# A change to a kernel

A Trainium2 kernel in raw Bass for eight cores. Each change is traced through the code before it is run; then its result is given, and at the end why.

## The reference

~~~python
import jax, jax.numpy as jnp
from jax import lax
import numpy as np
D_MODEL = 1024
BATCH = 4
SEQ = 4096
DEPTH = 1
DEC_BATCH = 16
DEC_SEQ = 16
PAST_LEN = 2048
CHUNK = 64
D_MIX = D_MODEL
D_POOL = D_MIX // 2
D_CONV = D_MIX - D_POOL
POOL_WINDOWS = (2, 4, 8, 16)
N_POOL_GROUPS = len(POOL_WINDOWS)
POOL_GROUP = D_POOL // N_POOL_GROUPS
POOL_STATE = max(POOL_WINDOWS) - 1
N_CONV_HEADS = 8
CONV_WIDTH = 3
CONV_STATE = CONV_WIDTH - 1
D_IN = D_POOL + 3 * D_CONV
N_MEM = 256
N_XHEADS = 4
XHEAD_DIM = D_MODEL // N_XHEADS
D_FF = 4 * D_MODEL
EPS = 1e-6
kernel_name = 'hybrid_pool_conv_stream_encoder_step'
def rmsnorm(x, g):
    x32 = x.astype(jnp.float32)
    y = x32 * lax.rsqrt(jnp.mean(jnp.square(x32), axis=-1, keepdims=True) + EPS)
    return (y * g.astype(jnp.float32)).astype(x.dtype)
def group_rmsnorm(y, g, n_groups):
    b, t, d = y.shape
    y32 = y.astype(jnp.float32).reshape(b, t, n_groups, d // n_groups)
    y32 = y32 * lax.rsqrt(jnp.mean(jnp.square(y32), axis=-1, keepdims=True) + EPS)
    return (y32.reshape(b, t, d) * g.astype(jnp.float32)).astype(y.dtype)
def pool_mix(u_ext, start_pos, w_pool, pool_scale):
    b, l, _ = u_ext.shape
    t = l - POOL_STATE
    u32 = u_ext.astype(jnp.float32)
    cs = jnp.cumsum(jnp.pad(u32, ((0, 0), (1, 0), (0, 0))), axis=1)
    pos = start_pos + jnp.arange(t, dtype=jnp.int32)
    lo = POOL_STATE + 1
    outs = []
    for gi, w in enumerate(POOL_WINDOWS):
        sl = slice(gi * POOL_GROUP, (gi + 1) * POOL_GROUP)
        win_sum = cs[:, lo:lo + t, sl] - cs[:, lo - w:lo - w + t, sl]
        cnt = jnp.minimum(pos + 1, w).astype(jnp.float32)[None, :, None]
        outs.append(win_sum / cnt - u32[:, POOL_STATE:, sl])
    pooled = jnp.stack(outs, axis=2)
    mapped = jnp.einsum('btgc,gcd->btgd', pooled, w_pool.astype(jnp.float32))
    return (mapped.reshape(b, t, D_POOL) * pool_scale.astype(jnp.float32)).astype(u_ext.dtype)
def conv_mix(bg, cg, h, conv_prev, w_conv):
    v = cg * h
    v_ext = jnp.concatenate([conv_prev.astype(v.dtype), v], axis=1)
    t = v.shape[1]
    z = sum(w_conv[k] * v_ext[:, k:k + t] for k in range(CONV_WIDTH))
    return bg * z, v_ext[:, -CONV_STATE:]
def memory_kv(mem, g_mem, w_k, w_v):
    m = rmsnorm(mem, g_mem)
    k = jnp.einsum('bmd,dhe->bmhe', m, w_k)
    v = jnp.einsum('bmd,dhe->bmhe', m, w_v)
    return k, v
def cross_attn(xn, mem_k, mem_v, w_q, w_co):
    q = jnp.einsum('btd,dhe->bthe', xn, w_q)
    s = jnp.einsum('bthe,bmhe->bhtm', q, mem_k).astype(jnp.float32) * (XHEAD_DIM ** -0.5)
    p = jax.nn.softmax(s, axis=-1).astype(mem_v.dtype)
    o = jnp.einsum('bhtm,bmhe->bthe', p, mem_v)
    return jnp.einsum('bthe,hed->btd', o, w_co)
def encoder_layer(x, pool_prev, conv_prev, start_pos, mem_k, mem_v,
                  g_mix_pre, w_in, w_pool, pool_scale, w_conv, g_pool_out, g_conv_out, w_out,
                  g_mix_post, g_x_pre, w_q, w_co, g_x_post, g_ff_pre, w_up, w_down, g_ff_post):
    xn = rmsnorm(x, g_mix_pre)
    proj = xn @ w_in
    u, bg, cg, h = jnp.split(proj, [D_POOL, D_POOL + D_CONV, D_POOL + 2 * D_CONV], axis=-1)
    u_ext = jnp.concatenate([pool_prev.astype(u.dtype), u], axis=1)
    y_pool = pool_mix(u_ext, start_pos, w_pool, pool_scale)
    y_conv, conv_state = conv_mix(bg, cg, h, conv_prev, w_conv)
    merged = jnp.concatenate([group_rmsnorm(y_pool, g_pool_out, N_POOL_GROUPS),
                              group_rmsnorm(y_conv, g_conv_out, N_CONV_HEADS)], axis=-1)
    x = x + rmsnorm(merged @ w_out, g_mix_post)
    x = x + rmsnorm(cross_attn(rmsnorm(x, g_x_pre), mem_k, mem_v, w_q, w_co), g_x_post)
    hid = jnp.square(jax.nn.relu(rmsnorm(x, g_ff_pre) @ w_up))
    x = x + rmsnorm(hid @ w_down, g_ff_post)
    return x, u_ext[:, -POOL_STATE:], conv_state
def setup_inputs(seed: int = 0) -> dict:
    key = jax.random.key(seed)
    ks = iter(jax.random.split(key, 40))
    def nrm(shape, scale):
        return jax.random.normal(next(ks), shape, jnp.float32) * scale
    def gain(shape):
        return 1.0 + nrm(shape, 0.05)
    L = DEPTH
    return {
        'x_prompt': nrm((BATCH, SEQ, D_MODEL), 1.0),
        'x_sample': nrm((DEC_BATCH, DEC_SEQ, D_MODEL), 1.0),
        'state_pool': nrm((L, DEC_BATCH, POOL_STATE, D_POOL), 1.0),
        'state_conv': nrm((L, DEC_BATCH, CONV_STATE, D_CONV), 1.0),
        'cache_mem_k': nrm((L, DEC_BATCH, N_MEM, N_XHEADS, XHEAD_DIM), 1.0),
        'cache_mem_v': nrm((L, DEC_BATCH, N_MEM, N_XHEADS, XHEAD_DIM), 1.0),
        'mem_prompt': nrm((BATCH, N_MEM, D_MODEL), 1.0),
        'g_mix_pre': gain((L, D_MODEL)),
        'w_in': nrm((L, D_MODEL, D_IN), D_MODEL ** -0.5),
        'w_pool': nrm((L, N_POOL_GROUPS, POOL_GROUP, POOL_GROUP), POOL_GROUP ** -0.5),
        'pool_scale': 0.5 + nrm((L, D_POOL), 0.1),
        'w_conv': nrm((L, CONV_WIDTH, D_CONV), CONV_WIDTH ** -0.5),
        'g_pool_out': gain((L, D_POOL)),
        'g_conv_out': gain((L, D_CONV)),
        'w_out': nrm((L, D_MIX, D_MODEL), D_MIX ** -0.5),
        'g_mix_post': gain((L, D_MODEL)),
        'g_mem': gain((L, D_MODEL)),
        'w_k': nrm((L, D_MODEL, N_XHEADS, XHEAD_DIM), D_MODEL ** -0.5),
        'w_v': nrm((L, D_MODEL, N_XHEADS, XHEAD_DIM), D_MODEL ** -0.5),
        'g_x_pre': gain((L, D_MODEL)),
        'w_q': nrm((L, D_MODEL, N_XHEADS, XHEAD_DIM), D_MODEL ** -0.5),
        'w_co': nrm((L, N_XHEADS, XHEAD_DIM, D_MODEL), D_MODEL ** -0.5),
        'g_x_post': gain((L, D_MODEL)),
        'g_ff_pre': gain((L, D_MODEL)),
        'w_up': nrm((L, D_MODEL, D_FF), D_MODEL ** -0.5),
        'w_down': nrm((L, D_FF, D_MODEL), D_FF ** -0.5),
        'g_ff_post': gain((L, D_MODEL)),
    }
def reference(x_prompt, x_sample, state_pool, state_conv, cache_mem_k, cache_mem_v, mem_prompt,
              g_mix_pre, w_in, w_pool, pool_scale, w_conv, g_pool_out, g_conv_out, w_out,
              g_mix_post, g_mem, w_k, w_v, g_x_pre, w_q, w_co, g_x_post,
              g_ff_pre, w_up, w_down, g_ff_post):
    yp, ys = x_prompt, x_sample
    bp = x_prompt.shape[0]
    pool_p, conv_p, mk_p, mv_p, pool_s, conv_s = [], [], [], [], [], []
    for l in range(DEPTH):
        lw = (g_mix_pre[l], w_in[l], w_pool[l], pool_scale[l], w_conv[l], g_pool_out[l],
              g_conv_out[l], w_out[l], g_mix_post[l], g_x_pre[l], w_q[l], w_co[l], g_x_post[l],
              g_ff_pre[l], w_up[l], w_down[l], g_ff_post[l])
        mk, mv = memory_kv(mem_prompt, g_mem[l], w_k[l], w_v[l])
        zero_pool = jnp.zeros((bp, POOL_STATE, D_POOL), yp.dtype)
        zero_conv = jnp.zeros((bp, CONV_STATE, D_CONV), yp.dtype)
        yp, sp, cp = encoder_layer(yp, zero_pool, zero_conv, 0, mk, mv, *lw)
        ys, ss, cs = encoder_layer(ys, state_pool[l], state_conv[l], PAST_LEN,
                                   cache_mem_k[l], cache_mem_v[l], *lw)
        pool_p.append(sp); conv_p.append(cp); mk_p.append(mk); mv_p.append(mv)
        pool_s.append(ss); conv_s.append(cs)
    return (yp, ys, jnp.stack(pool_p), jnp.stack(conv_p), jnp.stack(mk_p), jnp.stack(mv_p),
            jnp.stack(pool_s), jnp.stack(conv_s))
~~~

## The kernel

This version passes the check below. Parts that the changes do not touch are left out, as marked.

~~~python
import numpy as np
import concourse.bass as bass
import concourse.mybir as mybir
from concourse.bass_utils import run_bass_kernel_spmd
F32 = mybir.dt.float32
BF16 = mybir.dt.bfloat16
AF = mybir.ActivationFunctionType
ALU = mybir.AluOpType
_ESZ = {F32: 4, BF16: 2, mybir.dt.int32: 4, mybir.dt.uint8: 1}
def _esz(dt):
    return _ESZ[dt]
def ap_rects(ap):
    t = ap.tensor
    name = t.name
    esz = _esz(ap.dtype)
    a = list(ap.ap)
    off = int(ap.offset)
    space = str(t.space)
    if "DRAM" in space.upper() or "HBM" in space.upper():
        lo = off
        hi = off
        for st, cnt in a:
# ... lines 23 to 52 left out
        lo = c0
        hi = c0
# ... lines 55 to 65 left out
    for lo, hi in rs:
# ... lines 67 to 71 left out
def _ov(r, q):
    return r[0] < q[1] and q[0] < r[1] and r[2] < q[3] and q[2] < r[3]
def _covers(big, small):
    return big[0] <= small[0] and big[1] >= small[1] and big[2] <= small[2] and big[3] >= small[3]
# ... lines 76 to 78 left out
    def __init__(self, eng, fn, is_dma, name):
        self.eng = eng
        self.fn = fn
        self.is_dma = is_dma
        self.deps = {}
        self.needs_signal = False
        self.sigval = None
        self.sem = None
        self.semval = None
        self.name = name
# ... lines 89 to 106 left out
    def __init__(self, rect, writer, readers):
        self.rect = rect
        self.writer = writer
        self.readers = readers
class Prog:
    ENGS = ["pe", "act", "dve", "pool", "sp"]
    def __init__(self, nc, n_dma_sems=None):
        self.nc = nc
        self.ops = {e: [] for e in self.ENGS}
        self.state = {}
        self.n_dma_sems = n_dma_sems or {"sp": 20, "pool": 10, "act": 6}
        self.dma_rr = {e: 0 for e in self.ENGS}
        self.dma_last = {}
    def add(self, eng, fn, reads=(), writes=(), dma=False, name=""):
        op = Op(eng, fn, dma, name)
        op.idx = len(self.ops[eng])
        self.ops[eng].append(op)
        rkey = ("dma", id(op)) if dma else eng
        for ap in reads:
            tn, rects = ap_rects(ap)
            recs = self.state.setdefault(tn, [])
            for rect in rects:
                for rec in recs:
                    if _ov(rec.rect, rect):
                        if rec.writer is not None and rec.writer is not op:
                            op.deps.setdefault(rec.writer, "raw")
                            if op.deps[rec.writer] != "raw":
                                op.deps[rec.writer] = "raw"
                        rec.readers = [q for q in rec.readers if q[0] != rkey or not _covers(rect, q[1])]
                        rec.readers.append((rkey, rect, op))
        for ap in writes:
            tn, rects = ap_rects(ap)
            recs = self.state.setdefault(tn, [])
            for rect in rects:
                keep = []
                for rec in recs:
                    if _ov(rec.rect, rect):
                        if rec.writer is not None and rec.writer is not op:
                            op.deps.setdefault(rec.writer, "war")
                        for _, rr, rd in rec.readers:
                            if rd is not op and _ov(rr, rect):
                                op.deps.setdefault(rd, "war")
                        for piece in _minus(rec.rect, rect):
                            keep.append(Rec(piece, rec.writer, [q for q in rec.readers if _ov(q[1], piece)]))
                        continue
                    keep.append(rec)
                keep.append(Rec(rect, op, []))
                recs[:] = keep
        if dma:
            n = self.n_dma_sems[eng]
            slot = self.dma_rr[eng] % n
            self.dma_rr[eng] += 1
            prev = self.dma_last.get((eng, slot))
            op.sem = (eng, slot)
            op.semval = 16 if prev is None else prev.semval + 16
            if prev is not None:
                op.deps.setdefault(prev, "war")
            self.dma_last[(eng, slot)] = op
        return op
    def emit(self, final_wait_eng="sp"):
# ... lines 167 to 191 left out
        for e in ("pe", "act", "dve", "pool"):
            esem[e] = stack.enter_context(nc.semaphore("s_" + e))
        dsem = {}
        for e, n in self.n_dma_sems.items():
            for s in range(n):
                if (e, s) in self.dma_last:
                    dsem[(e, s)] = stack.enter_context(nc.semaphore("d_%s_%d" % (e, s)))
        def run(e, eng):
            seen = {}
            for op in self.ops[e]:
# ... lines 202 to 218 left out
                if op.is_dma:
                    ins.then_inc(dsem[op.sem], 16)
                elif op.needs_signal:
                    ins.then_inc(esem[e], 1)
            if e == final_wait_eng:
# ... lines 224 to 227 left out
        with nc.Block() as block:
            @block.tensor
            def _(eng):
                run("pe", eng)
            @block.scalar
            def _(eng):
                run("act", eng)
            @block.vector
            def _(eng):
                run("dve", eng)
            @block.gpsimd
            def _(eng):
                run("pool", eng)
            @block.sync
            def _(eng):
                run("sp", eng)
        stack.close()
    def stats(self):
        return {e: len(self.ops[e]) for e in self.ENGS}
NCORES = 8
D = 1024
TP = 2048
EPS = 1e-6
RING = 6
XH = 16
NB = 8
XW = 16 + NB * 128 + 32
MW = NB * 128 + 32
UW = 16 + NB * 128 + 64
VW = 2 + NB * 128 + 36
U_TILES = [[(0, 272), (272, 528), (528, 784), (784, 1072)], [(16, 528), (528, 1040)]]
A_TILES = [[(14, 368), (368, 720), (720, 1072)], [(16, 528), (528, 1040)]]
P_TILES = [[(0, 528), (528, 1072)], [(16, 528), (528, 1040)]]
P_AT = [(12, 16), (4, 8)]
MAP_AT = [[[(1, 8), (1, 9), (1, 10), (1, 11)], [(2, 3), (2, 5), (2, 7), (2, 9)], [(2, 11), (3, 0), (3, 2), (3, 4)]],
          [[(1, 4), (1, 5), (1, 6), (1, 7)], [(2, 2), (2, 3), (2, 4), (2, 5)]]]
F_TILES = [[(16, 368), (368, 720), (720, 1072)], [(16, 528), (528, 1040)]]
Q_TILES = [F_TILES[0], [(16, 400), (400, 784), (784, 1040)]]
SMP = "s"
def _blocks():
    out = []
    for g in range(2):
        out += [("w_in", 0, 0), ("w_in", 0, 2), ("w_in", 0, 3), ("w_in", 0, 1), ("w_out", 0, 0), ("w_out", 0, 1)]
        out += [("w_q", 0, 0), ("w_q", 0, 1)]
        if g == 0:
            out += [("w_k", 0, 0), ("w_k", 0, 1), ("w_v", 0, 0), ("w_v", 0, 1)]
            out += [("w_co", 0, 0), ("w_co", 0, 1)]
        else:
            out += [("vw", 0, 0), ("vw", 0, 1)]
        out += [("w_up", 0, c) for c in range(8)]
        out += [("w_down", q, h) for h in range(2) for q in range(4)]
    return out
def build_program():
    nc = bass.Bass("TRN2", target_bir_lowering=False)
    P = Prog(nc, n_dma_sems={"sp": 24, "pool": 12, "act": 2})
    def din(name, shape, dt=F32):
        return nc.dram_tensor(name, list(shape), dt, kind="ExternalInput")
    def dout(name, shape, dt=F32):
        return nc.dram_tensor(name, list(shape), dt, kind="ExternalOutput")
    xp = din("xp", [TP, D]); xh = din("xh", [XH, D]); xsm = din("xsm", [32, D])
    spool = din("spool", [2, 15, 512]); sconv = din("sconv", [2, 2, 512])
    ck = din("ck", [2, 256, D]); cv = din("cv", [2, 256, D]); mem = din("mem", [256, D])
    invc = din("invc", [128, 64]); pvec = din("pvec", [128, 24]); ident = din("ident", [128, 128])
    gnames = ["g_mix_pre", "g_mix_post", "g_x_pre", "g_x_post", "g_ff_pre", "g_ff_post", "g_mem"]
    gd = {n: din(n, [1, D]) for n in gnames}
    gcol = din("gcol", [128, 32])
    wd = {"w_in": din("w_in", [D, 2048]), "w_out": din("w_out", [D, D]), "w_k": din("w_k", [D, D]),
          "w_v": din("w_v", [D, D]), "w_q": din("w_q", [D, D]), "w_co": din("w_co", [D, D]),
# ... lines 296 to 301 left out
    kvsc = nc.dram_tensor("kvsc", [128, 2048], BF16, kind="Internal")
    vwsc = nc.dram_tensor("vwsc", [2, 128, 4096], BF16, kind="Internal")
    def sb(name, shape, dt=F32):
        return nc.alloc_sbuf_tensor(name, list(shape), dt)
    X = sb("X", [128, (NB + 1) * D])
# ... lines 307 to 309 left out
    un = sb("un", [128, 16896])
# ... lines 311 to 313 left out
    idf = sb("idf", [128, 128]); idb = sb("idb", [128, 128], BF16)
    ones = sb("ones", [128, 128], BF16); bd64 = sb("bd64", [128, 128], BF16)
    epsb = sb("epsb", [128, 1])
    gcs = sb("gcs", [128, 32]); pvt = sb("pvt", [128, 24]); psg = sb("psg", [128, 4])
# ... lines 318 to 320 left out
    psel = sb("psel", [128, 544])
    hu = sb("hu", [128, 64]); hv = sb("hv", [128, 8])
    psum = nc.alloc_psum_tensor("psum", [128, 4096], F32)
# ... lines 324 to 328 left out
    def uf(off, n):
        return un[:, off // 4: off // 4 + n]
    def ub(off, n):
        return unb[:, off // 2: off // 2 + n]
    lru = [0] * 8
# ... lines 334 to 336 left out
    def pick(ids):
        i = min(ids, key=lambda k: lru[k])
        lru_n[0] += 1
        lru[i] = lru_n[0]
        return i
    def bank():
        i = pick(bset[0])
        return psum[:, i * 512:(i + 1) * 512]
    def tbank():
        i = pick(tset[0])
        return psum[:, i * 512:(i + 1) * 512], psumb[:, i * 1024:(i + 1) * 1024]
    def pair():
        i = min((0, 2, 4), key=lambda k: max(lru[k], lru[k + 1]))
        lru_n[0] += 1
        lru[i] = lru[i + 1] = lru_n[0]
        return psum[:, i * 512:(i + 2) * 512]
    def mm(out, lhsT, rhs, start, stop):
        P.add("pe", lambda e: e.matmul(out, lhsT=lhsT, rhs=rhs, start=start, stop=stop),
              reads=[lhsT, rhs], writes=[out])
    def tr(out, in_, idn):
        P.add("pe", lambda e: e.transpose(out=out, in_=in_, identity=idn), reads=[in_, idn], writes=[out])
    def act(out, in_, func, scale=1.0, bias=None, accum=None):
        rd = [in_]
# ... lines 360 to 369 left out
        P.add("act", lambda e: e.activation(out=out, in_=in_, func=func, scale=scale, **kw), reads=rd, writes=wr)
    def tt(out, in0, in1, op):
        P.add("dve", lambda e: e.tensor_tensor(out=out, in0=in0, in1=in1, op=op), reads=[in0, in1], writes=[out])
    def ts(out, in0, s1, op0):
        rd = [in0] + ([] if isinstance(s1, float) else [s1])
        P.add("dve", lambda e: e.tensor_scalar(out=out, in0=in0, scalar1=s1, scalar2=None, op0=op0),
              reads=rd, writes=[out])
    def stt(out, in0, scalar, in1, op0, op1):
        rd = [in0, in1] + ([] if isinstance(scalar, float) else [scalar])
        P.add("dve", lambda e: e.scalar_tensor_tensor(out=out, in0=in0, scalar=scalar, in1=in1, op0=op0, op1=op1),
              reads=rd, writes=[out])
    def vcopy(out, in_):
        P.add("dve", lambda e: e.tensor_copy(out=out, in_=in_), reads=[in_], writes=[out])
    def vrecip(out, in_):
        P.add("dve", lambda e: e.reciprocal(out=out, in_=in_), reads=[in_], writes=[out])
    def vnegmax(out, in_):
        P.add("dve", lambda e: e.tensor_reduce(out=out, in_=in_, axis=mybir.AxisListType.X, op=ALU.max, negate=True),
              reads=[in_], writes=[out])
    def vmemset(ap, v):
        P.add("dve", lambda e: e.memset(ap, v), writes=[ap])
    def dma(q, out, in_, rd=True, wr=True):
        P.add(q, lambda e: e.dma_start(out=out, in_=in_), reads=[in_] if rd else [], writes=[out] if wr else [],
              dma=True)
# ... lines 393 to 395 left out
    due = []
    def later(n, fn):
        order[0] += 1
        due.append((now[0] + n + (0 if inside[0] else 1), order[0], fn))
    def tick():
        now[0] += 1
        inside[0] = True
        while True:
            ready = [d for d in due if d[0] <= now[0]]
            if not ready:
                break
            d = min(ready, key=lambda r: r[0:2])
            due.remove(d)
            d[2]()
        inside[0] = False
    def drain():
        while due:
            tick()
    seq = _blocks()
    class Stream:
        def __init__(self):
            self.issued = 0
            self.pos = 0
            self.avail = list(range(RING))
            self.slot_of = {}
            self.held = []
        def view(self, i):
            return ring[self.slot_of[i]][:, :].rearrange("p (kc n) -> p kc n", kc=8)
        def load_first(self):
            wn, r, c = seq[0]
            self.slot_of[0] = self.avail.pop(0)
            dst = self.view(0)
            for k in range(2):
                src = wd[wn][r * 1024 + k * 512:r * 1024 + (k + 1) * 512, c * 512:(c + 1) * 512].rearrange(
                    "(kc p) n -> p kc n", p=128)
                d = dst[:, k * 4:(k + 1) * 4, :]
                P.add("pool", lambda e, src=src, d=d: e.dma_start(out=d, in_=src), reads=[halo] if k == 0 else [],
                      writes=[d], dma=True)
            self.issued = 1
            return dst[:, 0:4, :]
        def load(self, after=None):
            while self.issued < len(seq) and self.avail:
                wn, r, c = seq[self.issued]
                self.slot_of[self.issued] = self.avail.pop(0)
                if wn == "vw":
                    dma("pool", ring[self.slot_of[self.issued]][:, :], vwsc[c])
                    self.issued += 1
                    continue
                src = wd[wn][r * 1024:(r + 1) * 1024, c * 512:(c + 1) * 512].rearrange("(kc p) n -> p kc n", p=128)
                dst = self.view(self.issued)
                P.add("pool", lambda e, src=src, dst=dst: e.dma_start(out=dst, in_=src),
                      reads=[] if after is None else [after], writes=[dst], dma=True)
                self.issued += 1
        def next(self):
            i = self.pos
            self.pos += 1
            self.held.append(i)
            return self.view(i)
        def keep(self, k=0):
            return self.slot_of[self.held.pop(k)]
        def give(self, slot):
            self.avail.append(slot)
            self.load()
        def free(self, k=0):
            i = self.held.pop(k)
            self.avail.append(self.slot_of[i])
            self.load()
    stream = Stream()
    def rows(blk):
        return 32 if blk == SMP else 128
    def xcol(blk):
        return 16 + NB * 128 if blk == SMP else 16 + 128 * blk
    def Xs(blk):
        k = NB if blk == SMP else blk
        return X[0:rows(blk), k * D:(k + 1) * D]
    def stat(k, j, r):
        return st[0:r, k * 8 + j:k * 8 + j + 1]
    def skey(blk):
        return NB if blk == SMP else blk
    def rstd(ss, t, o, n):
        act(t, ss, AF.Ln, scale=1.0 / n, bias=epsb[0:t.shape[0], 0:1])
        act(o, t, AF.Exp, scale=-0.5)
    xs_rr = [0]
    def pre_a(Xap, r, key, on_act=False, xs=None):
        if xs is None:
            k = xs_rr[0] % 2
            xs_rr[0] += 1
            xs = xsb[0:r, k * D:(k + 1) * D]
        act(xs, Xap, AF.Square, accum=stat(key, 3, r))
        rstd(stat(key, 3, r), stat(key, 4, r), stat(key, 5, r), D)
        if on_act:
            act(xs, Xap, AF.Copy, scale=stat(key, 5, r))
        else:
            ts(xs, Xap, stat(key, 5, r), ALU.mult)
        return xs
    def turn_rows(xs, r):
        tb = tbank()[1]
        for c in range(8):
            tr(tb[:, c * 128:c * 128 + r], xs[:, c * 128:(c + 1) * 128], idb[0:r, 0:r])
        return tb
    def pre_b(xs, r, gi, dst3):
        gain_out(turn_rows(xs, r), r, gi, dst3)
    def gain_out(tb, r, gi, dst3):
        src = tb.rearrange("p (c t) -> p c t", c=8)[:, :, 0:r]
        gb = gcs[:, gi * 8:(gi + 1) * 8].unsqueeze(2).to_broadcast([128, 8, r])
        tt(dst3, src, gb, ALU.mult)
    xT3 = xT[:, :].rearrange("p (c t) -> p c t", c=8)
    mg3 = mg[:, 0:8 * MW].rearrange("p (c t) -> p c t", c=8)
    def proj(w, jj, lo, hi):
        out = bank()[:, 0:hi - lo]
        for kc in range(8):
            mm(out, w[:, kc, jj * 128:(jj + 1) * 128], xT3[:, kc, lo:hi], kc == 0, kc == 7)
        return out
    WCO = lambda k, cc: pvt[:, 4 + k * 4 + cc: 5 + k * 4 + cc]
    GCO = lambda cc: pvt[:, 20 + cc:21 + cc]
    def load_gp(n):
        dma("sp", gp[:, :], gd[n][0:1, :].broadcast_to([128, D]), rd=False)
    U_OFF = 0
    V_OFF = 4 * UW * 4
    P_OFF = V_OFF + 4 * VW * 4
    S_OFF = P_OFF + 4 * MW * 2
    SW = [592, 528]
    sA_OFF = S_OFF
    sB_OFF = [sA_OFF + 16 * w for w in SW]
    SQ_OFF = [sB_OFF[g] + 12 * SW[g] for g in range(2)]
    RF_OFF = [o + 3072 for o in SQ_OFF]
    U3 = uf(U_OFF, 4 * UW).rearrange("p (g t) -> p g t", g=4)
    V3 = uf(V_OFF, 4 * VW).rearrange("p (g t) -> p g t", g=4)
    Z3 = uf(U_OFF, 4 * MW).rearrange("p (g t) -> p g t", g=4)
    PL3 = ub(P_OFF, 4 * MW).rearrange("p (g t) -> p g t", g=4)
    US = lambda g, lo, hi: U3[:, g, 16 + NB * 128:UW].rearrange("p (b c) -> p b c", b=2)[:, :, lo:hi]
    VS = lambda g, lo, hi: V3[:, g, 2 + NB * 128:VW].rearrange("p (b c) -> p b c", b=2)[:, :, lo:hi]
    PEND = 16 + NB * 128
    def b2(ap):
        return ap.rearrange("p (b c) -> p b c", b=2)
    def ev_u(g, ps, lo, hi, on_dve):
        h1 = min(hi, PEND)
        if on_dve:
            vcopy(U3[:, g, lo:h1], ps[:, 0:h1 - lo])
        else:
            act(U3[:, g, lo:h1], ps[:, 0:h1 - lo], AF.Copy)
        if hi > PEND:
            act(US(g, 16, 32), b2(ps[:, PEND - lo:hi - lo]), AF.Copy)
    def ev_C(cc, ps, lo, hi):
        l1 = max(lo, 14)
        h1 = min(hi, PEND)
        act(V3[:, cc, l1 - 14:h1 - 14], ps[:, l1 - lo:h1 - lo], AF.Copy)
        if hi > PEND:
            act(VS(cc, 2, 18), b2(ps[:, PEND - lo:hi - lo]), AF.Copy)
    def ev_h(cc, ps, lo, hi):
        l1 = max(lo, 14)
        h1 = min(hi, PEND)
        v = V3[:, cc, l1 - 14:h1 - 14]
        tt(v, ps[:, l1 - lo:h1 - lo], v, ALU.mult)
        if hi > PEND:
            v = VS(cc, 2, 18)
            tt(v, b2(ps[:, PEND - lo:hi - lo]), v, ALU.mult)
    def pool_ops(grp, lo, hi):
        l1 = max(lo, 16)
        h1 = UW if hi > PEND else hi
        W = h1 - l1 + 16
        sA = uf(sA_OFF, 4 * W).rearrange("p (g t) -> p g t", g=4)
        sB = uf(sB_OFF[grp], 3 * W).rearrange("p (g t) -> p g t", g=3)
        u = U3[:, :, l1 - 16:h1]
        p1 = min(hi, PEND)
        n = p1 - l1
        cur = (sA[:, 0, :], sB[:, 0, :], sA[:, 2, :], sB[:, 2, :])
        def fin(g):
            w = 2 << g
            if grp == 0 and lo == 0:
                tt(cur[g][:, 16:32], cur[g][:, 16:32], invcs[:, g * 16:(g + 1) * 16], ALU.mult)
            stt(PL3[:, g, l1 - 16:p1 - 16], cur[g][:, 16:16 + n], 1.0 / w, U3[:, g, l1:p1], ALU.mult, ALU.subtract)
            if hi > PEND:
                cs = b2(cur[g][:, 16 + n:W])[:, :, 16:32]
                stt(b2(PL3[:, g, NB * 128:MW]), cs, 1.0 / w, US(g, 16, 32), ALU.mult, ALU.subtract)
        return [lambda: tt(sA[:, :, 1:W], u[:, :, 1:W], u[:, :, 0:W - 1], ALU.add),
                lambda: fin(0),
                lambda: tt(sB[:, :, 3:W], sA[:, 1:4, 3:W], sA[:, 1:4, 1:W - 2], ALU.add),
                lambda: fin(1),
                lambda: tt(sA[:, 2:4, 7:W], sB[:, 1:3, 7:W], sB[:, 1:3, 3:W - 4], ALU.add),
                lambda: fin(2),
                lambda: tt(sB[:, 2, 15:W], sA[:, 3, 15:W], sA[:, 3, 7:W - 8], ALU.add),
                lambda: fin(3)]
    nrm_rr = [0]
    rf_rr = [0]
    def norm_fin(grp, sq, n, wmat, cnt, src, scal, dst):
        k = nrm_rr[0] % 2
        o2 = tbank()[0][:, 0:n]
# ... lines 584 to 594 left out
    map_rr = [0]
    def sq_slot(grp, n, in_map=False):
        if in_map:
            k = map_rr[0] % 4
            map_rr[0] += 1
            return stgb[:, 512 * k:512 * k + n]
        k = sq_rr[0] % 3
        sq_rr[0] += 1
        return ub(SQ_OFF[grp] + 1024 * k, n)
    def pool_map(grp, g, lo, hi):
        l1 = max(lo, 16) - 16
        h1 = hi - 16
        n = h1 - l1
        out = bank()[:, 0:n]
        mm(out, wpool[:, g * 128:(g + 1) * 128], PL3[:, g, l1:h1], True, True)
        sq = sq_slot(grp, n, True)
        act(sq, out, AF.Square, scale=pvt[:, g:g + 1])
        later(1, lambda: norm_fin(grp, sq, n, ones, 128, out, psg[:, g:g + 1], mg3[:, g, l1:h1]))
    def conv_a(grp, cc):
        act(Z3[:, cc, 0:NB * 128], V3[:, cc, 0:NB * 128], AF.Copy, scale=WCO(0, cc))
        if grp == 0:
            act(b2(Z3[:, cc, NB * 128:MW]), VS(cc, 0, 16), AF.Copy, scale=WCO(0, cc))
    def conv_b(grp, cc, k):
        z = Z3[:, cc, 0:NB * 128]
        stt(z, V3[:, cc, k:k + NB * 128], WCO(k, cc), z, ALU.mult, ALU.add)
        if grp == 0:
            z = b2(Z3[:, cc, NB * 128:MW])
            stt(z, VS(cc, k, k + 16), WCO(k, cc), z, ALU.mult, ALU.add)
    def mix_B(grp, w, cc, lo, hi):
        lo = max(lo, 16)
        n = hi - lo
        ps = proj(w, cc, lo, hi)
        y = Z3[:, cc, lo - 16:hi - 16]
        tt(y, ps, y, ALU.mult)
        sq = sq_slot(grp, n)
        act(sq, y, AF.Square)
        later(2, lambda: norm_fin(grp, sq, n, bd64, 64, y, GCO(cc), mg3[:, 4 + cc, lo - 16:hi - 16]))
    def state_out(grp, src, n, dst):
        ms = stg[0:n, D:D + 512]
        tb = tbank()[0]
        for g in range(4):
            tr(tb[0:n, g * 128:(g + 1) * 128], src(g), idf[:, :])
        vcopy(ms, tb[0:n, :])
        dma("sp", dst, ms, wr=False)
    USs = U3[:, :, 16 + NB * 128:UW].rearrange("p g (b c) -> p g b c", b=2)
    VSs = V3[:, :, 2 + NB * 128:VW].rearrange("p g (b c) -> p g b c", b=2)
    def phase_units(grp, ph):
        nt = len(A_TILES[grp])
        if ph == 0:
            return [(jj, tile) for tile in U_TILES[grp] for jj in range(4)]
        if ph == 1:
            return [(jj, A_TILES[grp][t]) for t in range(nt) for jj in range(4)]
        if ph == 2:
            return [(jj, A_TILES[grp][t]) for jj in range(4) for t in range(nt)]
        if nt == 2:
            return [(jj, A_TILES[grp][t]) for t in range(nt) for jj in range(4)]
        return [(j2 + jj, A_TILES[grp][t]) for j2 in (0, 2) for t in range(nt) for jj in range(2)]
    def stage_A(grp, fill):
        tiles = A_TILES[grp]
# ... lines 654 to 656 left out
        maps = {}
        for tm, at in enumerate(MAP_AT[grp]):
            for g in range(4):
                maps[at[g]] = (g, tm)
        def pool_some(n):
            for _ in range(n):
                if poolq:
                    poolq.pop(0)[1]()
        def conv_some():
            if convq:
                cc, k = convq.pop(0)
                conv_b(grp, cc, k)
                conv_done[cc] += 1
        def conv_start(cc):
            conv_a(grp, cc)
            convq.extend([(cc, 1), (cc, 2)])
        n_all = 0
        for ph in range(4):
            w = stream.next()
            units = phase_units(grp, ph)
            for n, (jj, (lo, hi)) in enumerate(units):
                if n_all in P_AT[grp]:
                    k = P_AT[grp].index(n_all)
                    poolq.extend((P_TILES[grp][k][0], f) for f in pool_ops(grp, *P_TILES[grp][k]))
                if ph == 0:
                    ev_u(jj, proj(w, jj, lo, hi), lo, hi, grp == 0 and n in (5, 7, 9, 11))
                elif ph == 1:
                    ev_C(jj, proj(w, jj, lo, hi), lo, hi)
                elif ph == 2:
                    ev_h(jj, proj(w, jj, lo, hi), lo, hi)
                    if (lo, hi) == tiles[-1]:
                        later(1, lambda jj=jj: conv_start(jj))
                else:
                    while conv_done[jj] < 2:
                        conv_some()
                    mix_B(grp, w, jj, lo, hi)
                if (ph, n) in maps:
                    g, tm = maps[(ph, n)]
                    while any(q[0] < tiles[tm][1] for q in poolq):
                        pool_some(1)
                    pool_map(grp, g, *tiles[tm])
# ... lines 698 to 700 left out
                if grp == 1 or ph == 3 or n % 2 == 1:
                    conv_some()
                if ph == 3 and n == 3:
                    if grp == 0:
                        vt = mgf[:, 4352:4368]
                        vcopy(hv[:, :].rearrange("p (g c) -> p g c", g=4), V3[:, :, NB * 128:NB * 128 + 2])
                        vcopy(vt.rearrange("p (g b c) -> p g b c", g=4, b=2), VSs[:, :, :, 16:18])
                        later(3, lambda vt=vt: state_out(grp, lambda g: vt[:, g * 4:(g + 1) * 4], 4, o_conv_s[:, :]))
                    else:
                        later(3, lambda: state_out(grp, lambda g: V3[:, g, NB * 128:NB * 128 + 2], 2, o_conv_p[:, :]))
                n_all += 1
            if ph == 1:
# ... lines 713 to 715 left out
                if grp == 0:
                    ut = mgf[:, 4224:4352]
                    vcopy(ut.rearrange("p (g b c) -> p g b c", g=4, b=2), USs[:, :, :, 16:32])
                    later(3, lambda ut=ut: state_out(grp, lambda g: ut[:, g * 32:(g + 1) * 32], 32, o_pool_s[:, :]))
                else:
                    later(3, lambda: state_out(grp, lambda g: hu[:, g * 16:(g + 1) * 16], 16, o_pool_p[:, :]))
            stream.free()
        assert not convq and not poolq
    o_rr = [0]
    aq = []
    def weave():
        if aq:
            attn_half(*aq.pop(0))
    def from_mg(blk, kc):
        c0 = xcol(blk) - 16
        return mg3[:, kc, c0:c0 + rows(blk)]
    def from_p(blk, kc):
        if blk == SMP:
            return mgs3[:, kc, :]
        return PT3[blk // 4][:, kc, (blk % 4) * 128:(blk % 4 + 1) * 128]
    def out_block(blk, ws, gi, lhs):
# ... lines 737 to 749 left out
        O = stg[0:r, k * D:(k + 1) * D]
# ... lines 751 to 756 left out
        def p2():
            xs = pre_a(xb, r, key, par)
            later(3, lambda: pre_b(xs, r, gi, xT3[:, :, c0 + 16:c0 + 16 + r]))
# ... lines 760 to 762 left out
    Q_OFF = 0
    PT_OFF = 16896
    PB_OFF = PT_OFF + 16384
    KVP_OFF = PB_OFF + 4096
    KVS_OFF = KVP_OFF + 8192
    MT_OFF = 63488
# ... lines 769 to 776 left out
    KVO = [mgf[:, 0:1024], mgf[:, 1024:2048]]
    mT3 = ub(MT_OFF, 2048).rearrange("p (c t) -> p c t", c=8)
    PT3 = [ub(PT_OFF + 8192 * k, 4096).rearrange("p (c t) -> p c t", c=8) for k in range(2)]
    def q_unit(w, half, jj, lo, hi):
        ps = proj(w, jj, lo, hi)
        act(qT3[:, half * 4 + jj, lo - 16:hi - 16], ps, AF.Copy, scale=0.0625)
# ... lines 783 to 797 left out
        rd = ast[0:r, a0 + 8:a0 + 10]
# ... lines 799 to 811 left out
            def s3():
                vrecip(rd, den)
                for h in range(2):
                    ph = pb[:, h * 256:(h + 1) * 256]
                    ts(ph, ph, rd[:, h:h + 1], ALU.mult)
                def s4():
                    tb = tbank()[1]
                    for c in range(4):
                        tr(tb[:, c * r:(c + 1) * r], pb[:, c * 128:(c + 1) * 128], idb[0:r, 0:r])
                    vcopy(dst, tb[:, 0:4 * r].rearrange("p (c t) -> p c t", c=4))
                    later(1, lambda: attn_done.add((key, hp)))
                later(1 + in_co[0], s4)
            later(1, s3)
        later(1, s2)
    def pv_sample():
        for s in range(2):
            out = bank()[:, 0:128]
            for j in range(8):
                for mc in range(2):
                    mm(out[:, j * 16:(j + 1) * 16], vS_s[s][:, mc * D + j * 128:mc * D + (j + 1) * 128],
                       PTS3[:, (j // 2) * 2 + mc, 16 * s:16 * s + 16], mc == 0, mc == 1)
            vcopy(mgs3[:, :, 16 * s:16 * s + 16], out.rearrange("p (j t) -> p j t", j=8))
    def ck_unit(i):
        b, mc = i // 2, i % 2
        tb = tbank()[1]
        for j in range(8):
            tr(tb[:, j * 128:(j + 1) * 128], ckb[b][:, mc * D + j * 128:mc * D + (j + 1) * 128], idb[:, :])
        vcopy(kT_s[b].rearrange("p (j m) -> p j m", j=8)[:, :, mc * 128:(mc + 1) * 128],
              tb.rearrange("p (j m) -> p j m", j=8))
# ... lines 841 to 857 left out
                def turn(half=half, mc=mc, c=c):
                    tb = tbank()[1]
                    for jj in range(4):
                        tr(tb[:, jj * 128:(jj + 1) * 128], nat[:, c + jj * 128:c + (jj + 1) * 128], idb[:, :])
                    vcopy(dstT[:, half * 4:half * 4 + 4, mc * 128:(mc + 1) * 128],
                          tb[:, 0:512].rearrange("p (j m) -> p j m", j=4))
# ... lines 864 to 890 left out
        for t, (lo, hi) in enumerate(tiles):
# ... lines 892 to 941 left out
    hid3 = ub(0, 32 * MW).rearrange("p (c t) -> p c t", c=32)
    def up_unit(w, c, jj, lo, hi):
        ps = proj(w, jj, lo, hi)
        h = hid3[:, c * 4 + jj, lo - 16:hi - 16]
        act(h, ps, AF.Relu)
        tt(h, h, h, ALU.mult)
# ... lines 948 to 965 left out
    def obuf(blk):
        k = skey(blk)
        return mgf[0:rows(blk), k * 512:(k + 1) * 512]
    def stage_down(grp, hook):
# ... lines 970 to 974 left out
        for h in range(2):
            ws = [stream.next() for _ in range(4)]
            for si, sub in enumerate(subs):
                bks = {b: bank() for b in sub}
                for q in range(4):
                    for b in sub:
                        r = rows(b)
                        c0 = xcol(b) - 16
                        if b == SMP:
                            for kc in range(8):
                                j = kc % 4
                                mm(bks[b][32 * j:32 * j + 32, :], hid3[:, q * 8 + kc, c0:c0 + r], ws[q][:, kc, :],
                                   q == 0 and kc < 4, q == 3 and kc >= 4)
                            if q == 3:
                                act(smx, bks[b], AF.Copy)
                                later(1, lambda h=h: smp_sum(grp, h))
                        else:
                            for kc in range(8):
                                mm(bks[b], hid3[:, q * 8 + kc, c0:c0 + r], ws[q][:, kc, :],
                                   q == 0 and kc == 0, q == 3 and kc == 7)
                            if q == 3:
                                down_evac(grp, h, b, bks[b])
# ... lines 997 to 1001 left out
        bset[0], tset[0] = list(range(6)), [6, 7]
    smx = psel[:, 32:544]
    def smp_sum(grp, h):
        out = bank()[0:32, :]
        mm(out, psel[:, 0:32], smx, True, True)
        down_evac(grp, h, SMP, out)
    def down_evac(grp, h, b, ps):
        r = rows(b)
        key = skey(b)
        if h == 0:
            O = obuf(b)
            act(O, ps, AF.Square, accum=stat(key, 6, r))
            tt(O, ps, gp[0:r, 0:512], ALU.mult)
            return
        k = o_rr[0] % 2
        o_rr[0] += 1
        O = stg[0:r, k * D:k * D + 512]
        act(O, ps, AF.Square, accum=stat(key, 7, r))
        act(stat(key, 0, r), stat(key, 6, r), AF.Identity, bias=stat(key, 7, r))
        rstd(stat(key, 0, r), stat(key, 1, r), stat(key, 2, r), D)
        tt(O, ps, gp[0:r, 512:1024], ALU.mult)
        xb = Xs(b)
        def fin():
            stt(xb[:, 0:512], obuf(b), stat(key, 2, r), xb[:, 0:512], ALU.mult, ALU.add)
            stt(xb[:, 512:1024], O, stat(key, 2, r), xb[:, 512:1024], ALU.mult, ALU.add)
            if b == SMP:
                dma("sp", ysm[:, :], xb, wr=False)
            else:
                r0 = (grp * NB + b) * 128
                dma("sp", yp[r0:r0 + 128, :], xb, wr=False)
        fin()
    def xrow(grp, b):
        r0 = (grp * NB + b) * 128
        return xp[r0:r0 + 128, :]
    halo = stg[0:16, 0:D]
    memx = [uf(PT_OFF + 8192, 1024), uf(PT_OFF + 12288, 1024)]
    xs_pro = [ub(P_OFF + 2048 * i, 1024) for i in range(4)]
    xs_mem = [ub(KVP_OFF + 2048 * i, 1024) for i in range(2)]
    stT = mgf[0:32, 0:512]
    scT = mgf[0:4, 512:1024]
    dma("sp", halo, xh[:, :], rd=False)
    first = stream.load_first()
    dma("sp", Xs(0), xrow(0, 0), rd=False)
    dma("sp", idf[:, :], ident[:, :], rd=False)
    dma("sp", gcs[:, :], gcol[:, :], rd=False)
    dma("sp", Xs(1), xrow(0, 1), rd=False)
    P.add("sp", lambda e: e.dma_start(out=Xs(2), in_=xrow(0, 2)), reads=[first], writes=[Xs(2)], dma=True)
    for b in (3, 4):
        dma("sp", Xs(b), xrow(0, b), rd=False)
    dma("sp", pvt[:, :], pvec[:, :], rd=False)
    dma("sp", invcs[:, :], invc[:, :], rd=False)
    for b in (5, 6, 7):
        dma("sp", Xs(b), xrow(0, b), rd=False)
    dma("sp", Xs(SMP), xsm[:, :], rd=False)
    P.add("pool", lambda e: e.dma_start(out=wpool[:, :].rearrange("p (g d) -> p g d", g=4),
                                        in_=w_pool.rearrange("g c d -> c g d")),
          reads=[Xs(3)], writes=[wpool[:, :]], dma=True)
    stream.load(after=Xs(4))
    vmemset(epsb[:, :], EPS)
    vmemset(ones[:, :], 1.0)
    vmemset(ub(S_OFF, 512), 1.0)
    vmemset(bd64[:, :], 0.0)
    vmemset(bd64[0:64, 0:64], 1.0)
    vmemset(bd64[64:128, 64:128], 1.0)
    vmemset(stT, 0.0)
    for b in range(2):
        dma("sp", stT[b * 16 + 1:b * 16 + 16, :], spool[b], rd=False)
    dma("sp", scT, sconv.rearrange("b r c -> (b r) c"), rd=False)
    vcopy(idb[:, :], idf[:, :])
    tt(psel[:, 0:32], idf[:, 0:32], idf[:, 32:64], ALU.add)
    tt(psel[:, 0:32], psel[:, 0:32], idf[:, 64:96], ALU.add)
    tt(psel[:, 0:32], psel[:, 0:32], idf[:, 96:128], ALU.add)
    pre_q = [(halo, 16, 9, 0, xT3[:, :, 0:16])]
    for b in (0, 1, 2, 3, 4, 5, 6, 7, SMP):
        pre_q.append((Xs(b), rows(b), skey(b), 0, xT3[:, :, xcol(b):xcol(b) + rows(b)]))
    pre_xs = [xs_pro[k % 4][0:q[1], :] for k, q in enumerate(pre_q)]
    pre_tb = {}
    def c_a(k):
        xap, r, key, gi, dst = pre_q[k]
        act(pre_xs[k], xap, AF.Square, accum=stat(key, 3, r))
        rstd(stat(key, 3, r), stat(key, 4, r), stat(key, 5, r), D)
    def c_s(k):
        xap, r, key, gi, dst = pre_q[k]
        ts(pre_xs[k], xap, stat(key, 5, r), ALU.mult)
    def c_t(k):
        pre_tb[k] = turn_rows(pre_xs[k], pre_q[k][1])
    def c_g(k):
        xap, r, key, gi, dst = pre_q[k]
        gain_out(pre_tb.pop(k), r, gi, dst)
    warm = ub(S_OFF, 512)
    def c_w(n):
        out = bank()
        for _ in range(n):
            mm(out, ones[:, :], warm, True, True)
    def chain(text):
        for w in text.split():
            {"A": c_a, "S": c_s, "T": c_t, "G": c_g, "W": c_w}[w[0]](int(w[1:]))
    CHAIN = {0: "A3", 2: "A4", 3: "W8 S3 T3 G3 W8 S4 T4 G4 A5 A6 W4", 4: "A7", 5: "S5 T5 S6 G5 A8", 6: "T6 G6", 7: "S7 A9",
             8: "T7 S8 G7", 9: "T8 G8", 10: "S9", 11: "W3 T9 G9 W2"}
    chain("W11 A0 A1 S0 T0 G0 W2 A2 S1 T1 G1 W7 S2 T2 G2 W5")
    def states_in():
        tb = tbank()[0]
        for g in range(4):
            tr(tb[:, g * 32:(g + 1) * 32], stT[:, g * 128:(g + 1) * 128], idf[0:32, 0:32])
            tr(tb[:, 128 + g * 4:132 + g * 4], scT[:, g * 128:(g + 1) * 128], idf[0:4, 0:4])
        vcopy(USs[:, :, :, 0:16], tb[:, 0:128].rearrange("p (g b c) -> p g b c", g=4, b=2))
        vcopy(VSs[:, :, :, 0:2], tb[:, 128:144].rearrange("p (g b c) -> p g b c", g=4, b=2))
    def fill0(phase, n, total):
        if phase == 0:
            chain(CHAIN.get(n, ""))
            if n == 13:
                states_in()
            elif n == 15:
                tt(psg[:, :], pvt[:, 0:4], pvt[:, 16:20], ALU.mult)
        elif phase == 2 and n == 0:
            load_gp("g_mix_post")
    def fill1(phase, n, total):
        if (phase, n) == (2, 0):
            for b in range(NB):
                dma("sp", Xs(b), xrow(1, b), rd=False)
    mem_xs = [None, None]
    def mem_step(u):
        if u in (1, 3):
            mem_xs[u // 2] = pre_a(memx[u // 2], 128, 10 + u // 2, False, xs_mem[u // 2])
        elif u in (5, 6):
            mc = u - 5
            pre_b(mem_xs[mc], 128, 3, mT3[:, :, mc * 128:(mc + 1) * 128])
    def hook0(h, n):
        if h:
            return
        if n == 0:
            for j in range(2):
                dma("sp", stg[:, j * D:(j + 1) * D], xrow(1, j), rd=False)
        j = n // 4
        if j < NB and n % 4 == 1:
            sl = stg[:, (j % 2) * D:(j % 2 + 1) * D]
            xs = pre_a(sl, 128, 12 + j % 2)
            if j + 2 < NB:
                dma("sp", sl, xrow(1, j + 2), rd=False)
            later(2, lambda: pre_b(xs, 128, 0, xT3[:, :, xcol(j):xcol(j) + 128]))
    def cache_loads():
        for mc in range(2):
            dma("sp", memx[mc], mem[mc * 128:(mc + 1) * 128, :], rd=False)
        for b in range(2):
            P.add("pool", lambda e, b=b: e.dma_start(out=ckb[b].rearrange("p (mc n) -> p mc n", mc=2),
                                                     in_=ck[b].rearrange("(mc p) n -> p mc n", p=128)),
                  writes=[ckb[b]], dma=True)
            P.add("pool", lambda e, b=b: e.dma_start(out=vS_s[b].rearrange("p (mc n) -> p mc n", mc=2),
                                                     in_=cv[b].rearrange("(mc p) n -> p mc n", p=128)),
                  writes=[vS_s[b]], dma=True)
    for grp in range(2):
        if grp == 1:
            for g in range(4):
                vcopy(U3[:, g, 0:16], hu[:, g * 16:(g + 1) * 16])
                vcopy(V3[:, g, 0:2], hv[:, g * 2:(g + 1) * 2])
        stage_A(grp, fill0 if grp == 0 else fill1)
        later(5, cache_loads if grp == 0 else lambda: dma("sp", kT_p, kvsc[:, :]))
        ws = [stream.next(), stream.next()]
        for b in ([0, 1, 2, 3, SMP, 4, 5, 6, 7] if grp == 0 else range(NB)):
# ... lines 1161 to 1174 left out
_CACHE = {}
def _get_program():
    if "nc" not in _CACHE:
        _CACHE["nc"], _CACHE["P"] = build_program()
    return _CACHE["nc"]
def kernel(x_prompt, x_sample, state_pool, state_conv, cache_mem_k, cache_mem_v, mem_prompt,
# ... lines 1181 to 1220 left out
    R = res.results
# ... lines 1222 to 1239 left out
~~~

## The check

Each version is built for the chip and then run in the instruction-level simulator with its race detector on. The run must end, and the outputs must be finite and agree with the reference within bounds. A version can fail by a data race, a semaphore race, a deadlock, NaN or inf, wrong values, a read of memory that it has not written, or a refusal by the build. The simulator fills memory that was never written with NaN and refuses most reads of bytes that still belong to an earlier tile.

## Change 1, to the kernel above

~~~diff
--- before.py
+++ after.py
@@ -257,9 +257,9 @@
 VW = 2 + NB * 128 + 36
 U_TILES = [[(0, 272), (272, 528), (528, 784), (784, 1072)], [(16, 528), (528, 1040)]]
 A_TILES = [[(14, 368), (368, 720), (720, 1072)], [(16, 528), (528, 1040)]]
-P_TILES = [[(0, 528), (528, 1072)], [(16, 528), (528, 1040)]]
-P_AT = [(12, 16), (4, 8)]
-MAP_AT = [[[(1, 8), (1, 9), (1, 10), (1, 11)], [(2, 3), (2, 5), (2, 7), (2, 9)], [(2, 11), (3, 0), (3, 2), (3, 4)]],
+P_TILES = [[(0, 272), (272, 784), (784, 1072)], [(16, 528), (528, 1040)]]
+P_AT = [(4, 12, 16), (4, 8)]
+MAP_AT = [[[(1, 3), (1, 5), (1, 7), (1, 9)], [(1, 11), (2, 1), (2, 3), (2, 5)], [(2, 7), (2, 9), (2, 11), (3, 1)]],
           [[(1, 4), (1, 5), (1, 6), (1, 7)], [(2, 2), (2, 3), (2, 4), (2, 5)]]]
 F_TILES = [[(16, 368), (368, 720), (720, 1072)], [(16, 528), (528, 1040)]]
 Q_TILES = [F_TILES[0], [(16, 400), (400, 784), (784, 1040)]]
@@ -514,7 +514,7 @@
     V_OFF = 4 * UW * 4
     P_OFF = V_OFF + 4 * VW * 4
     S_OFF = P_OFF + 4 * MW * 2
-    SW = [592, 528]
+    SW = [528, 528]
     sA_OFF = S_OFF
     sB_OFF = [sA_OFF + 16 * w for w in SW]
     SQ_OFF = [sB_OFF[g] + 12 * SW[g] for g in range(2)]
@@ -679,7 +679,7 @@
                     k = P_AT[grp].index(n_all)
                     poolq.extend((P_TILES[grp][k][0], f) for f in pool_ops(grp, *P_TILES[grp][k]))
                 if ph == 0:
-                    ev_u(jj, proj(w, jj, lo, hi), lo, hi, grp == 0 and n in (5, 7, 9, 11))
+                    ev_u(jj, proj(w, jj, lo, hi), lo, hi, grp == 0 and 4 <= n < 8)
                 elif ph == 1:
                     ev_C(jj, proj(w, jj, lo, hi), lo, hi)
                 elif ph == 2:
@@ -1035,17 +1035,17 @@
         return xp[r0:r0 + 128, :]
     halo = stg[0:16, 0:D]
     memx = [uf(PT_OFF + 8192, 1024), uf(PT_OFF + 12288, 1024)]
-    xs_pro = [ub(P_OFF + 2048 * i, 1024) for i in range(4)]
+    xs_pro = [ub(V_OFF + 2048 * i, 1024) for i in range(5)]
     xs_mem = [ub(KVP_OFF + 2048 * i, 1024) for i in range(2)]
     stT = mgf[0:32, 0:512]
     scT = mgf[0:4, 512:1024]
     dma("sp", halo, xh[:, :], rd=False)
     first = stream.load_first()
     dma("sp", Xs(0), xrow(0, 0), rd=False)
-    dma("sp", idf[:, :], ident[:, :], rd=False)
-    dma("sp", gcs[:, :], gcol[:, :], rd=False)
+    dma("act", idf[:, :], ident[:, :], rd=False)
+    dma("act", gcs[:, :], gcol[:, :], rd=False)
     dma("sp", Xs(1), xrow(0, 1), rd=False)
-    P.add("sp", lambda e: e.dma_start(out=Xs(2), in_=xrow(0, 2)), reads=[first], writes=[Xs(2)], dma=True)
+    P.add("sp", lambda e: e.dma_start(out=Xs(2), in_=xrow(0, 2)), reads=[Xs(1)], writes=[Xs(2)], dma=True)
     for b in (3, 4):
         dma("sp", Xs(b), xrow(0, b), rd=False)
     dma("sp", pvt[:, :], pvec[:, :], rd=False)
@@ -1059,7 +1059,7 @@
     stream.load(after=Xs(4))
     vmemset(epsb[:, :], EPS)
     vmemset(ones[:, :], 1.0)
-    vmemset(ub(S_OFF, 512), 1.0)
+    vmemset(ub(65536, 512), 1.0)
     vmemset(bd64[:, :], 0.0)
     vmemset(bd64[0:64, 0:64], 1.0)
     vmemset(bd64[64:128, 64:128], 1.0)
@@ -1068,13 +1068,10 @@
         dma("sp", stT[b * 16 + 1:b * 16 + 16, :], spool[b], rd=False)
     dma("sp", scT, sconv.rearrange("b r c -> (b r) c"), rd=False)
     vcopy(idb[:, :], idf[:, :])
-    tt(psel[:, 0:32], idf[:, 0:32], idf[:, 32:64], ALU.add)
-    tt(psel[:, 0:32], psel[:, 0:32], idf[:, 64:96], ALU.add)
-    tt(psel[:, 0:32], psel[:, 0:32], idf[:, 96:128], ALU.add)
     pre_q = [(halo, 16, 9, 0, xT3[:, :, 0:16])]
     for b in (0, 1, 2, 3, 4, 5, 6, 7, SMP):
         pre_q.append((Xs(b), rows(b), skey(b), 0, xT3[:, :, xcol(b):xcol(b) + rows(b)]))
-    pre_xs = [xs_pro[k % 4][0:q[1], :] for k, q in enumerate(pre_q)]
+    pre_xs = [xs_pro[k % 5][0:q[1], :] for k, q in enumerate(pre_q)]
     pre_tb = {}
     def c_a(k):
         xap, r, key, gi, dst = pre_q[k]
@@ -1088,7 +1085,7 @@
     def c_g(k):
         xap, r, key, gi, dst = pre_q[k]
         gain_out(pre_tb.pop(k), r, gi, dst)
-    warm = ub(S_OFF, 512)
+    warm = ub(65536, 512)
     def c_w(n):
         out = bank()
         for _ in range(n):
@@ -1096,9 +1093,9 @@
     def chain(text):
         for w in text.split():
             {"A": c_a, "S": c_s, "T": c_t, "G": c_g, "W": c_w}[w[0]](int(w[1:]))
-    CHAIN = {0: "A3", 2: "A4", 3: "W8 S3 T3 G3 W8 S4 T4 G4 A5 A6 W4", 4: "A7", 5: "S5 T5 S6 G5 A8", 6: "T6 G6", 7: "S7 A9",
-             8: "T7 S8 G7", 9: "T8 G8", 10: "S9", 11: "W3 T9 G9 W2"}
-    chain("W11 A0 A1 S0 T0 G0 W2 A2 S1 T1 G1 W7 S2 T2 G2 W5")
+    CHAIN = {0: "A4", 1: "S4 T4 G4", 2: "A5", 3: "A6", 4: "A7", 6: "S5 W2 T5", 7: "S6 W3 G5 T6 W3 G6 A8",
+             8: "S7 T7 A9", 9: "G7 S8", 10: "T8 G8 S9", 11: "W2 T9 G9 W2"}
+    chain("W11 A0 A1 S0 T0 G0 W2 A2 S1 T1 S2 G1 W3 T2 G2 A3 W6 S3 T3 G3")
     def states_in():
         tb = tbank()[0]
         for g in range(4):
@@ -1113,6 +1110,10 @@
                 states_in()
             elif n == 15:
                 tt(psg[:, :], pvt[:, 0:4], pvt[:, 16:20], ALU.mult)
+        elif phase == 3 and n == 11:
+            tt(psel[:, 0:32], idf[:, 0:32], idf[:, 32:64], ALU.add)
+            tt(psel[:, 0:32], psel[:, 0:32], idf[:, 64:96], ALU.add)
+            tt(psel[:, 0:32], psel[:, 0:32], idf[:, 96:128], ALU.add)
         elif phase == 2 and n == 0:
             load_gp("g_mix_post")
     def fill1(phase, n, total):
@@ -1138,7 +1139,9 @@
             xs = pre_a(sl, 128, 12 + j % 2)
             if j + 2 < NB:
                 dma("sp", sl, xrow(1, j + 2), rd=False)
-            later(2, lambda: pre_b(xs, 128, 0, xT3[:, :, xcol(j):xcol(j) + 128]))
+            dst = xT3[:, :, xcol(j):xcol(j) + 128]
+            P.add("sp", lambda e: e.dma_start(out=dst, in_=xs, transpose=True), reads=[xs], writes=[dst], dma=True)
+            later(7, lambda: tt(dst, dst, gcs[:, 0:8].unsqueeze(2).to_broadcast([128, 8, 128]), ALU.mult))
     def cache_loads():
         for mc in range(2):
             dma("sp", memx[mc], mem[mc * 128:(mc + 1) * 128, :], rd=False)
~~~

### Trace

1. Hunks, in order.
   - `P_TILES`, `P_AT`, `MAP_AT`: group 0 gets three pooling tiles, queued at units 4, 12 and 16, and maps start at (1,3).
   - `SW[0]` goes from 592 to 528, which moves `sB_OFF`, `SQ_OFF` and `RF_OFF` for group 0.
   - `ev_u`: units 4..7 evacuate on the vector engine.
   - `xs_pro`: five slots at `V_OFF`, was four at `P_OFF`.
   - `idf` and `gcs` load on the act queue; the `Xs(2)` load depends on `Xs(1)`.
   - Warm operand moves to byte 65536 of `un`.
   - `psel` sums move to `fill0` phase 3, n 11.
   - `CHAIN` and the opening chain are re-timed.
   - `hook0`: eight PE transposes plus gain become one SP `dma_start(..., transpose=True)` into `xT3` and an in-place gain `later(7)`.

2. Byte map of `un` (16896*4 = 67584 bytes). UW = 1104, so V_OFF = 17664. VW = 1062, so P_OFF = 17664+16992 = 34656. MW = 1056, so S_OFF = 43104. Then sB = 43104+8448 = 51552, SQ = 57888, RF = 60960, the figures group 1 already had. Warm occupies 65536..66560, inside the tensor.

3. Do the sums fit 528 columns? Tile (0,272): l1 = 16, W = 272. Tile (272,784): W = 528. Tile (784,1072): h1 = UW = 1104, W = 336. sA needs at most 16*528 = 8448 bytes and sB 12*528 = 6336, exactly the gaps. It fits with nothing over.

4. Are pooled columns complete? PL3 gets 0..256, 256..768, 768..1024, then the sample part, where 16+n = 272 and W-272 = 64 = 2*32. No column is missed.

5. Is U written before each pooling tile reads it? The extension at `n_all` 4 follows units 0..3, which wrote (0,272) for all four jj. At 12, units 4..11 have written 272..784, and the read starts at 256. At 16 the sample tile and `states_in` (n 13) are done. `invcs` is read earlier than before, but its DMA was added beforehand, so `P.add` records a raw dependency.

6. Maps: (1,3) is `n_all` 19, tile hi 368. The loop pops while `q[0] < 368`, so tiles 0 and 272 finish; columns up to 352 are present. For hi 720 the columns reach 704, below 768. For hi 1072, the loop at (2,7) covers the 784 tile. The twelve keys are distinct and all exist. `psg` is written at phase 0 n 15, before unit 19. Map squares lie in the first 4096 bytes of `stg`; `ms` starts at column D, byte 4096.

7. Z3 lies over U: can `conv_a` overwrite U while the last tile's pooling ops are still queued? `conv_start` comes from phase 2, n 2, with `later(1)`, while the map point whose loop covers the last tile moved from (2,3) to (2,7). The routine popping is in left-out lines. The old forced pop at (1,8) left at most the eight ops of its last tile; the new one at (1,3) leaves at most eight too, five units earlier. If the same unseen pops then run, the new queue is never longer than the old after (1,8). The moved map point takes away no protection that existed, since (2,3) also followed the trigger.

8. Prologue slots: five at 17664..27904, inside V. V3 is first written by `states_in` at n 13 (sample columns) and then by `ev_C`. The last read, T9, is issued at n 11. Writes to PL3 and the sum scratch from unit 4 on no longer touch these slots. The `un`/`unb` alias was already needed for `warm` against sA; `ap_rects` is partly unseen.

9. Chain by hand. Opening: G0, G1, G2, G3 complete. n 0: A4 (slot 4). n 1: S4 T4 G4. n 2: A5 in slot 0, after T0. n 3: A6 slot 1; n 4: A7 slot 2. n 6: S5 T5. n 7: G5, T6, G6, A8 slot 3. n 8: S7 T7, A9 slot 4. n 9..11: G7, G8, G9. Each k has A, S, T, G in order. Units 4..7 read xT 272..528, made by k 3 and 4: ready by n 1. Units 8..11 need k 5 and 6: n 7. Units 12..15 need k 7, 8, 9: n 11. At most one turned block is pending beside the next, so two transpose banks suffice.

10. Warm data: `vmemset(ub(65536, 512), 1.0)` precedes the first W. No printed writer touches those bytes in phase 0; norms begin in phase 1.

11. Act DMAs: `n_dma_sems` gives act 2, so the two loads take slots 0 and 1, each at 16. The Trainium skill's DMA page allows ACT as an HWDGE issuer. `vcopy(idb, idf)` still sees the raw dependency. `Xs(2)` waits for an earlier SP load, so no cycle arises.

12. `psel`: phase 3 of group 0 has 12 units, so n reaches 11, the call being in left-out lines. Its printed readers are in `smp_sum`, in the down stage. `smx` uses columns 32..544, separate from 0..32.

13. DMA transpose legality. Source `xs` is bf16 [128,1024] in SBUF; destination is bf16 [128,8,128] in SBUF. The DMA page of the Trainium skill asks for HWDGE, SBUF destination, 2-byte data, partitions in multiples of 16 and 32-byte alignment. Within a row, the destination starts at 2*(16+128j) = 32+256j, and row c adds 2144 = 67*32 bytes. Both are multiples of 32; the source slots are 2048 bytes apart. The base of `xT` is not printed. Required meaning: dst[p,c,t] = xs[t,128c+p], the natural blocked transpose. Whether the builder accepts that 3-D shape is not stated; the Trainium skill does not say. This stays open as a risk.

14. Transposing streams: the printed diff has only SP issuing them, so the silent corruption between two streams needs a second one that does not appear. Remote writes are absent from the printed lines.

15. Ordering in `hook0`. j = 0 at n 1: `pre_a` writes xs on the vector engine, the DMA gets a raw dependency on it and war dependencies on earlier xT readers. The gain reads dst and gets raw on the DMA; it fires about n 8. j = 2 at n 9 reuses xs slot 0, and the DMA reader (key `("dma", id(op))`) gives a war wait. j = 7 at n 29 gains about n 36; h = 1 still runs its units before stage A reads xT. `dst` and `xs` are locals of each call, so late lambdas keep their own. Every wait points to an earlier added op; SP waiting on the vector engine and back cannot close a cycle.

16. Gain arithmetic: the old source was a bf16 PSUM view, now bf16 SBUF, so the values match. In-place `tt` has matching element order.

17. Weighing: no fault is established. The riskiest access is the SP transpose into `xT3`; its alignment and `reads=[xs], writes=[dst]` support it, leaving only builder shape rules. The next risk is U under Z, closed by the queue comparison. The forecast is a pass, with a build refusal as the main alternative.

Verdict before the run: it passes the check (chance of passing: 70 in 100).

### Result

The version passed the check. It also gave the right result on a Trainium2 chip.

## Why change 1 passed

A near version produced NaN or inf:

~~~text
NonfiniteError: un has 121 nan elements, 0.18463134765625%
~~~

From that version to this one:

~~~diff
--- before.py
+++ after.py
@@ -1060,5 +1060,5 @@
     vmemset(epsb[:, :], EPS)
     vmemset(ones[:, :], 1.0)
-    vmemset(ub(S_OFF, 512), 1.0)
+    vmemset(ub(65536, 512), 1.0)
     vmemset(bd64[:, :], 0.0)
     vmemset(bd64[0:64, 0:64], 1.0)
@@ -1086,5 +1086,5 @@
         xap, r, key, gi, dst = pre_q[k]
         gain_out(pre_tb.pop(k), r, gi, dst)
-    warm = ub(S_OFF, 512)
+    warm = ub(65536, 512)
     def c_w(n):
         out = bank()
~~~

The weakest place is the warm operand. At the old address it fills bytes 43104..44128 of `un`, the start of `sA`. The first pooling op, `tt(sA[:, :, 1:W], ...)` with W = 272, writes fp32 over bytes 4..1088 of that region, so over 1020 of the 1024 warm bytes.

Before the change this was harmless. `P_AT` queued pooling at unit 12, and the last `W` stood at n 11. Now pooling is queued at unit 4, while `CHAIN` still issues `W` at n 6, 7 and 11. `warm = ub(65536, 512)` and its memset move the operand to bytes 65536..66560, past the sums, with no printed writer in phase 0.

The message fits: 121 of 65536 elements is 0.18463134765625%, and 65536 = 128 × 512, the size of `warm`. Read as bf16, the low half of an fp32 has an all-ones exponent about once in 256; 128 × 255 such halves give about 127. The first such read is likely `W2` at n 6; the message names no instruction.

`P.add` orders the overwrite and the matmul, so no race arises. The rule comes from the message: the checker rejects a NaN operand. `c_w` keeps no handle on its output, so harm on a chip is unlikely (near version not run there).

The trace in hindsight. The forecast was right. Step 10 decided it: "No printed writer touches those bytes in phase 0". It did not say that the old address would now meet `sA`, and step 17 ranked the transpose first.

Step 7's reason for "takes away no protection that existed" does not hold. (2,3) does follow the trigger at (2,2), but that does not put it after `conv_a`. `later(1)` outside a tick sets `now + 2`, so at one tick per unit the (2,3) map point preceded `conv_a`; (2,7) does not. The close rests on unseen pops and ticks.

Step 8 is false in "sum scratch ... no longer touch": the old slots end at 42848, before 43104.

Step 12 rested on the unseen fill call, step 13 on unprinted dtypes and base of `xT`. The result settles the transpose's shape and the pooling order for this version.

To carry over. When a change starts a scratch writer earlier, list every dummy or warm-up read that aliases that scratch and compare its last issue with the new first write; a discarded result does not exempt its operand from this checker's NaN test.
